# A change to a kernel

A Trainium2 kernel in raw Bass. Each change is traced through the code before it is run; then its result is given, and at the end why.

## The inputs

From the reference program:

~~~python
D_MODEL = 1024
BATCH = 1
SEQ = 256
DEPTH = 2
CHUNK = 128
EPS = 1e-6
A_GROUPS = 4
A_GROUP_DIM = 128
A_WIDTH = A_GROUPS * A_GROUP_DIM
B_HEADS = 4
B_KEY_DIM = 64
B_VAL_DIM = 128
B_QK_WIDTH = B_HEADS * B_KEY_DIM
B_V_WIDTH = B_HEADS * B_VAL_DIM
B_GATE_RANK = 16
B_GATE_NORMALIZER = 16.0
EVEN_SPLITS = (A_WIDTH, A_WIDTH, B_QK_WIDTH, B_QK_WIDTH, B_GATE_RANK, B_V_WIDTH, B_V_WIDTH)
EVEN_IN = sum(EVEN_SPLITS)
EVEN_MIX_WIDTH = A_WIDTH + B_V_WIDTH
C_HEADS = 16
C_HEAD_DIM = 64
C_WIDTH = C_HEADS * C_HEAD_DIM
ODD_SPLITS = (C_WIDTH, C_WIDTH, C_WIDTH, C_WIDTH, C_HEADS)
ODD_IN = sum(ODD_SPLITS)
D_FF_DENSE = 2816
N_EXPERTS = 8
TOP_K = 2
D_FF_EXPERT = 3584
N_EVEN = (DEPTH + 1) // 2
N_ODD = DEPTH // 2
GRID_W = 64
CTX_LEN = 256
ROPE_THETA = 10000.0
Q_BLOCK = 128
MLA_HEADS = 4
MLA_Q_RANK = 256
MLA_KV_RANK = 128
MLA_NOPE = 64
MLA_ROPE = 32
MLA_V = 64
DIFF_HEADS = 4
DIFF_QK = 32
DIFF_V = 2 * DIFF_QK
GQA_HEADS = 8
GQA_KV_HEADS = 2
GQA_DIM = 64
def setup_inputs(seed=0):
    out = dict(first_inputs(seed))
    for name, value in second_inputs(seed + 1).items():
        if name != "x":
            out[name + "_2"] = value
    return out
def setup_inputs(seed=0):
    import zlib
    import numpy as np
    out = dict(_drawn_inputs(seed))
    spreads = {}
    factors = {'even_ln_b': 3.379,
     'odd_q_g': 4.427,
     'odd_k_g': 4.613,
     'g_attn_pre_2': 2.837,
     'g_mla_q_2': 8.0,
     'g_mla_kv_2': 6.627,
     'lambda_q2_2': 4.157,
     'lambda_k2_2': 7.056,
     'g_diff_sub_2': 12.034,
     'g_gqa_q_2': 8.0,
     'g_gqa_k_2': 8.0,
     'g_ffn_post_2': 2.896,
     'lambda_q1_2': 4.005,
     'lambda_k1_2': 8.0}
    for name, (base, spread) in spreads.items():
        noise = np.random.default_rng([zlib.crc32(name.encode()), seed]).standard_normal(out[name].shape)
        drawn = base * np.exp(spread * noise) if base else spread * noise
        out[name] = __import__('jax').numpy.asarray(drawn.astype(out[name].dtype))
    for name, factor in factors.items():
        out[name] = (out[name] * factor).astype(out[name].dtype)
    return out
~~~

## The kernel

This version passes the check below. Parts that the changes do not touch are left out, as marked.

~~~python
from contextlib import ExitStack
import numpy as np
import concourse.bass as bass
from concourse import mybir
ALU = mybir.AluOpType
ACT = mybir.ActivationFunctionType
AX = mybir.AxisListType
# ... lines 8 to 13 stand in the diff
T = 256
CHUNK = 128
# ... lines 16 to 19 left out
SUB = 32
C_HEADS = 16
# ... lines 22 to 29 stand in the diff
MLA_SCALE = 96.0 ** -0.5
DIFF_SCALE = 32.0 ** -0.5
LAMBDA_INIT = [0.8 - 0.6 * float(np.exp(-0.3 * l)) for l in range(2)]
RING = 6
# ... lines 34 to 40 stand in the diff
for _name, _count in SECTIONS:
    START[_name] = _n
# ... lines 43 to 61 left out
TOTAL = sum(n for _, n in stream_order())
VEC = {}
# ... lines 64 to 75 left out
MAT = {}
_n = 0
# ... lines 78 to 84 stand in the diff
class Seen:
    def __init__(self):
# ... lines 87 to 92 left out
def build(nc, w_packs, vecs, mats, x_t, ctx_t, w_s_t, b_s_row, ln_g_row, ln_b_row, gate_up, out_t):
    with ExitStack() as stack:
        def sb(name, shape, dt=F32):
            return stack.enter_context(nc.sbuf_tensor(name, shape, dt))
        made = {}
        def ev(name):
            if name not in made:
                made[name] = stack.enter_context(nc.semaphore(name))
            return made[name]
# ... lines 102 to 104 left out
        lat = sb("lat", [P, KT, T])
        con = sb("con", [P, KT, T])
        h_hi = sb("h_hi", [P, KT, T], F32R)
        h_lo = sb("h_lo", [P, KT, T], F32R)
        tmp = sb("tmp", [P, KT, T])
        sq = sb("sq", [P, KT, T])
# ... lines 111 to 116 left out
        logit, sg, prod = (logit_sg[:, n * 2 * T:(n + 1) * 2 * T].rearrange("p (a t) -> p a t", t=T) for n in range(3))
        f_hi = sb("f_hi", [P, 2, T], F32R)
        f_lo = sb("f_lo", [P, 2, T], F32R)
        mod = sb("mod", [P, 2, N_ADA, 2])
        gains = sb("gains", [P, 2, 4, KT, 2])
        small = sb("small", [P, 64])
        cond_s = sb("cond_s", [P, KT, 2])
# ... lines 124 to 129 stand in the diff
            return vec[:, a:a + n] if j is None else vec[:, a + j:a + j + 1]
        def M(name):
            a, n = MAT[name]
            return mat[:, a:a + n]
        at = [0]
        def part(*shape, start=None):
# ... lines 136 to 148 left out
        U = part(4, T, start=0)
# ... lines 150 to 154 left out
        OG = part(4, T)
# ... lines 156 to 172 left out
        OO = part(8, T)
        OC = part(T)
        ONC = part(T)
# ... lines 176 to 184 stand in the diff
        VM = part(4, 256)
        VD = part(4, 256)
# ... lines 187 to 190 left out
        ZR = part(8, T)
        KPE = part(T)
# ... lines 193 to 198 stand in the diff
        def odd_heads():
# ... lines 200 to 279 left out
        def _(pe):
# ... lines 281 to 283 left out
            def mm3(out, a_hi, a_lo, first, last, w_slot, cols, swap=False, check=False):
                hi, lo = w_hi[:, w_slot, cols], w_lo[:, w_slot, cols]
                for n, (x, y) in enumerate(((hi, a_hi), (hi, a_lo), (lo, a_hi))):
                    if swap:
                        x, y = y, x
                    ins = pe.matmul(out, x, y, start=first and n == 0, stop=last and n == 2, skip_group_check=check)
                return ins
# ... lines 291 to 309 left out
            def lin_all_read():
                pe.wait_ge(ev("lin_read"), lin[0])
# ... lines 312 to 315 left out
                    ins = pe.matmul(half(6, 0), M("ones"), sq[:, k, :], start=k == 0, stop=k == tiles - 1)
# ... lines 317 to 330 left out
                def down(s, par, p, first=False, last=False):
                    pe.wait_ge(lo_done, p + 1)
                    pe.wait_ge(ev("act_ready"), up_base + s + 1)
                    slot = (base + par[1]) % RING
                    for m in range(KT):
                        ins = mm3(half(m // 2, m % 2), f_hi[:, par[0], :], f_lo[:, par[0], :],
                                  first and m % 2 == 0, last, slot, slice(m * P, (m + 1) * P), check=True)
                    ins.then_inc(pack_used, 1)
# ... lines 339 to 349 left out
            def attention(kind):
# ... lines 351 to 369 left out
                def turn(u):
# ... lines 371 to 377 left out
                def values(i):
                    hd = heads[i]
                    bank, row, w = hd["out"]
# ... lines 381 to 399 left out
                seen.next(ev("exp_done"), len(units))
# ... lines 401 to 406 stand in the diff
                    pe.wait_ge(ev("ada_row"), g - 2)
                for q in range(4):
                    pe.wait_ge(lo_done, p + q + 1)
# ... lines 410 to 413 left out
                    ins.then_inc(pack_used, 1)
# ... lines 415 to 502 left out
                linear()
# ... lines 504 to 520 stand in the diff
                    only_kv = l == 1 and stream == "context"
                    norm_sum()
# ... lines 523 to 536 left out
                    pe.wait_ge(lo_done, pos[0] + 1)
# ... lines 538 to 583 left out
        def _(act):
# ... lines 585 to 588 left out
            def A(out, in_, func, **kw):
                return act.activation(out, in_, func, **kw)
            def step(ins):
                steps[0] += 1
                ins.then_inc(ev("act_step"), 1)
            def settle():
                act.wait_ge(ev("act_step"), steps[0])
            def wait(name, n=1):
                act.wait_ge(ev(name), seen.next(ev(name), n))
            def split_at(p, slot, turn, reuse):
                act.wait_ge(raw_in[slot], 16 * turn + 16)
                if reuse:
                    act.wait_ge(pack_used, p - RING + 1)
                    act.wait_ge(lo_done, p - RING + 1)
                A(w_hi[:, slot, :], raw[:, slot, :], ACT.Copy).then_inc(hi_done, 1)
            def split_to(p):
                while nsplit[0] < min(p, TOTAL):
                    n = nsplit[0]
                    split_at(n, n % RING, n // RING, n >= RING)
                    nsplit[0] += 1
# ... lines 609 to 645 left out
            def ffn(n_steps):
# ... lines 647 to 662 left out
                last = p0 + 3 * n_steps >= TOTAL
                head, tail = 2, 4 if last else 0
# ... lines 665 to 674 left out
            def attention(kind):
                heads, n_keys = heads_and_keys(kind)
                for u in range(2 * len(heads) + 1):
                    if u < 2 * len(heads):
                        n = n_keys(u % 2) * P
                        wait("max_ready")
                        src = logit[:, u % 2, 0:n] if kind == "odd" else psum[u % 2][:, 0:n]
                        A(prob[:, u % 2, 0:n], src, ACT.Exp, bias=small[:, 8 + u % 2:9 + u % 2],
                          accum_out=small[:, 10 + u % 2:11 + u % 2]).then_inc(ev("exp_done"), 1)
                    if u >= 1:
# ... lines 685 to 690 left out
                        out = prob_t[:, i % 2, :].rearrange("p (s t) -> p s t", t=T)[:, 0:ns, c * P:(c + 1) * P]
# ... lines 692 to 697 stand in the diff
            def ada_row(g, j):
                act.wait_ge(pack_used, g * 4 + 4)
                if not isinstance(g, int) or g >= 3:
                    act.wait_ge(ev("ada_turned"), g - 2)
                A(ada_rows[0:2, j, :], psum[4 + j][0:2, :], ACT.Copy).then_inc(ev("ada_row"), 1)
# ... lines 703 to 713 left out
            A(small[:, 4:8], psum[6][:, 0:4], ACT.Exp).then_inc(ev("lam_exp"), 1)
# ... lines 715 to 776 left out
            A(OF[0:C_HEADS], OF[0:C_HEADS], ACT.Identity, bias=V("forget_bias")[0:C_HEADS]).then_inc(ev("f_ready"), 1)
# ... lines 778 to 780 left out
            A(ONC[0:C_HEADS], ONC[0:C_HEADS], ACT.Ln, bias=V("one")[0:C_HEADS]).then_inc(ev("softplus_ready"), 1)
            for which, x in enumerate((OQ, OK)):
# ... lines 783 to 786 left out
                for b in range(4):
                    step(A(sq[:, 2 * b:2 * b + 2, :], psum[b][:, :].rearrange("p (a t) -> p a t", a=2), ACT.Ln,
                           scale=1.0 if which == 0 else 1.0 / 64, bias=V("eps64") if which == 0 else V("eps")))
                settle()
                A(sq[:], sq[:], ACT.Exp, scale=-0.5).then_inc(ev("rs_ready"), 1)
# ... lines 792 to 794 left out
            wait("x_ready")
            norm(lat, lambda k: V("zero"))
# ... lines 797 to 803 stand in the diff
                for s, (stream, x) in enumerate((("context", con), ("latents", lat))):
# ... lines 805 to 807 left out
                    if (l, s) == (0, 0):
                        act.wait_ge(ev("con_in"), 16)
                        wait("x_ready")
# ... lines 811 to 883 left out
        def _(v):
# ... lines 885 to 889 left out
            def step(ins):
                steps[0] += 1
                ins.then_inc(ev("dve_step"), 1)
            def settle():
                v.wait_ge(ev("dve_step"), steps[0])
            def link(ins):
                step(ins)
                settle()
            def wait(name, n=1):
                v.wait_ge(ev(name), seen.next(ev(name), n))
            def split_at(p, slot, reuse):
                v.wait_ge(hi_done, p + 1)
                if reuse:
                    v.wait_ge(pack_used, p - RING + 1)
                v.tensor_tensor(w_lo[:, slot, :], raw[:, slot, :], w_hi[:, slot, :].bitcast(F32), ALU.subtract)\
                    .then_inc(lo_done, 1)
            def split_to(p):
                while nsplit[0] < min(p, TOTAL):
                    n = nsplit[0]
                    split_at(n, n % RING, n >= RING)
                    nsplit[0] += 1
            def norm(x, gain, shift=None, out=None):
# ... lines 912 to 922 left out
                for k in range(KT):
                    wait("h_hi_ready")
                    v.scalar_tensor_tensor(h_lo[:, k, :], tmp[:, k, :], shift(k), h_hi[:, k, :].bitcast(F32), ALU.add,
                                           ALU.subtract).then_inc(ev("h_ready"), 1)
# ... lines 927 to 935 left out
            def add_linears(x):
                for m in range(KT):
                    split_to(2 * N_ADA + npos[0] + AHEAD)
                    npos[0] += 1
                    v.wait_ge(pack_used, 2 * N_ADA + npos[0])
                    b = 4 + nlin[0] % 2
                    nlin[0] += 1
# ... lines 943 to 962 stand in the diff
                        .then_inc(ev("act_ready"), 1)
                    for j in range(3):
                        p = p0 + off + j
# ... lines 966 to 990 stand in the diff
                link(v.scalar_tensor_tensor(out, x, 0.0, t, ALU.min, ALU.subtract))
            def attention(kind, pair_done):
# ... lines 993 to 998 left out
                for u in range(total + 3):
                    if u < total:
# ... lines 1001 to 1003 left out
                        src = psum[u % 2][:, 0:n]
                        if kind == "odd":
# ... lines 1006 to 1011 left out
                            src = logit[:, c, 0:n]
# ... lines 1013 to 1059 left out
            v.tensor_tensor(WS, WS, M("mask01").unsqueeze(1).to_broadcast([P, 4, P]), ALU.mult).then_inc(ev("ws_ready"), 1)
# ... lines 1061 to 1142 left out
            def add_down():
                v.wait_ge(pack_used, 2 * N_ADA + npos[0])
                for b in range(4):
                    step(v.tensor_tensor(lat[:, 2 * b:2 * b + 2, :], lat[:, 2 * b:2 * b + 2, :],
                                         psum[b][:, :].rearrange("p (a t) -> p a t", a=2), ALU.add))
                settle()
                v.sem_inc(ev("x_ready"), 1)
# ... lines 1150 to 1160 left out
            v.scalar_tensor_tensor(OK, OK, V("odd_k_g"), sq[:], ALU.mult, ALU.mult).then_inc(ev("qk_ready"), 1)
            def odd_pair(hd):
                t = hd["tile"]
                v.tensor_tensor(tmp[:, t, :], half(hd["out"][0], 0), OO[:, t, :], ALU.mult).then_inc(ev("pair_read"), 1)
            attention("odd", odd_pair)
            v.wait_ge(ev("pair_read"), seen.next(ev("pair_read"), 8))
            def hand_on():
                for k in range(KT):
                    v.sem_inc(ev("scaled"), 1)
# ... lines 1170 to 1181 left out
            v.tensor_tensor(small[:, 24:26].unsqueeze(2), top[:, :, 1:2], top[:, :, 0:1], ALU.subtract).then_inc(ev("top_diff"), 1)
            wait("top_exp")
# ... lines 1184 to 1204 stand in the diff
                for s, (stream, x) in enumerate((("context", con), ("latents", lat))):
                    only_kv = l == 1 and stream == "context"
# ... lines 1207 to 1217 left out
                    v.sem_inc(ev("latents_normed"), 1)
# ... lines 1219 to 1258 left out
                    v.sem_inc(ev("diff_ready"), 1)
# ... lines 1260 to 1263 left out
                    def post(which):
                        norm(ZR, lambda k: gains[:, l, which, k, col:col + 1])
                        link(v.tensor_tensor(x[:], x[:], tmp[:], ALU.add))
                        v.sem_inc(ev("x_ready"), 1)
# ... lines 1268 to 1271 left out
            v.sem_inc(ev("out_ready"), 1)
def _column_packs(w):
    k, n = w.shape
    pad = -n % P
    if pad:
        w = np.concatenate([w, np.zeros((k, pad), w.dtype)], axis=1)
    return w.reshape(KT, P, -1, P).transpose(2, 1, 0, 3).reshape(-1, P, PACK)
# ... lines 1279 to 1298 stand in the diff
        packs[START[name]:START[name] + values.shape[0]] = values
# ... lines 1300 to 1308 left out
    put("odd_o", _column_packs(a["odd_w_o"][0]))
    put("router", _column_packs(a["odd_router"][0]))
# ... lines 1311 to 1317 stand in the diff
        ckv, kpe = kva[:, :128], kva[:, 128:]
        kpe = np.concatenate([np.zeros((D, 64), w.dtype), kpe], axis=1)
# ... lines 1320 to 1327 left out
def _vectors(a):
    vec = np.zeros((P, N_VEC), np.float32)
    def put(name, values):
        at, n = VEC[name]
        values = np.asarray(values).reshape(-1)
        rows = values.size // n
        vec[0:rows, at:at + n] = values.reshape(n, rows).T
# ... lines 1335 to 1344 left out
    put("odd_q_g", np.tile(a["odd_q_g"][0], 2))
    put("odd_k_g", np.tile(a["odd_k_g"][0], 2))
# ... lines 1347 to 1356 left out
def _matrices():
    mat = np.zeros((P, N_MAT), np.float32)
    def put(name, values):
        at, n = MAT[name]
        mat[0:values.shape[0], at:at + values.shape[1]] = values
# ... lines 1362 to 1368 left out
    for name, dim, first in (("mla", 32, 64), ("diff", 32, 0), ("gqa", 64, 0)):
# ... lines 1370 to 1384 left out
        put("sin_" + name, sin)
    pick = np.zeros((N_EXP, N_EXP * P))
# ... lines 1387 to 1393 stand in the diff
    return np.ascontiguousarray(x.T.reshape(KT, P, T).transpose(1, 0, 2)).reshape(P, KT * T)
# ... lines 1395 to 1417 left out
~~~

## The check

Each version is built for the chip and then run in the instruction-level simulator with its race detector on. The run must end, and the outputs must be finite and agree with the reference within bounds. A version can fail by a data race, a semaphore race, a deadlock, NaN or inf, wrong values, a read of memory that it has not written, or a refusal by the build. The simulator fills memory that was never written with NaN and refuses most reads of bytes that still belong to an earlier tile.

## Change 1, to the kernel above

~~~diff
--- before.py
+++ after.py
@@ -8,6 +8,7 @@
 F32 = mybir.dt.float32
 F32R = mybir.dt.float32r
 U32 = mybir.dt.uint32
+I32 = mybir.dt.int32
 P = 128
 D = 1024
 KT = D // P
@@ -22,8 +23,9 @@
 FF = 2816
 FF_STEPS = FF // P
 N_EXP, FF_EXP = 8, 3584
-EXP_STEPS = FF_EXP // P
-MOE_STEPS = N_EXP * EXP_STEPS
+WIDE = 512
+GROUPS = FF_EXP // WIDE
+EXP_PACKS = 12 * GROUPS
 GRID_W = 64
 ROPE_THETA = 10000.0
 MLA_QK = 96
@@ -34,7 +36,7 @@
 AHEAD = 5
 N_EVEN_IN, N_ODD_IN, N_IN, N_IN_KV, N_ADA = 21, 33, 16, 8, 48
 SECTIONS = [("ada0", N_ADA), ("ada1", N_ADA), ("even_in", N_EVEN_IN), ("even_o", 8), ("even_ffn", 3 * FF_STEPS),
-            ("odd_in", N_ODD_IN), ("odd_o", 8), ("router", 1), ("moe", 3 * MOE_STEPS)]
+            ("odd_in", N_ODD_IN), ("odd_o", 8), ("router", 1), ("moe", N_EXP * EXP_PACKS)]
 for _l in range(2):
     SECTIONS += [(f"in{_l}", N_IN), (f"kvb{_l}", 1), (f"qb{_l}", 1), (f"out{_l}", 8), (f"ffn{_l}", 3 * FF_STEPS)]
 START, _n = {}, 0
@@ -78,7 +80,7 @@
 for _name, _count in [("ident", P), ("ones", P), ("block64", P), ("mask01", P), ("mask_add", P),
                       ("rot_mla", P), ("rot_diff", P), ("rot_gqa", P),
                       ("cos_mla", T), ("sin_mla", T), ("cos_diff", T), ("sin_diff", T), ("cos_gqa", T),
-                      ("sin_gqa", T), ("pick", N_EXP * P), ("iota", N_EXP), ("head_id", C_HEADS)]:
+                      ("sin_gqa", T), ("pick", N_EXP * P), ("iota", P), ("head_id", C_HEADS)]:
     MAT[_name] = (_n, _count)
     _n += _count
 N_MAT = _n
@@ -124,6 +126,8 @@
         ada_rows = logit_sg[0:2, :].rearrange("p (g c) -> p g c", c=512)
         neg_lam = sb("neg_lam", [P, 2])
         g_sub = sb("g_sub", [P, 2])
+        choice_t = sb("choice_t", [P, T], F32R)
+        fullest = sb("fullest", [P, 2], I32)
         arena = sb("arena", [P, 11264])
         def V(name, j=None):
             a, n = VEC[name]
@@ -176,9 +180,15 @@
         OF = part(T)
         GB = part(8, T, start=0)
         RL = part(2, P, start=2048)
-        GATE = part(2, N_EXP)
+        GATE = part(2, N_EXP + 1)
+        SLOT = part(2, N_EXP + 1)
+        SEL = part(2, N_EXP)
         GATE2 = part(2, N_EXP)
         GT = part(T)
+        HT = part(2, D)
+        CHOICE = part(2, P)
+        CUR_SLOT, CUR_GATE = small[:, 48:50], small[:, 50:52]
+        SLOT_GATE = small[:, 52:53]
         KM = part(4, 2 * T, start=0)
         KD2 = part(2, 2 * T)
         KG = part(2 * T)
@@ -193,6 +203,14 @@
         psum = [stack.enter_context(nc.psum_tensor(f"bank{b}", [P, 512], F32)) for b in range(8)]
         def half(b, j):
             return psum[b][:, j * T:(j + 1) * T]
+        SG_WIDE = sg.rearrange("p a t -> p (a t)")
+        PROD_WIDE = prod.rearrange("p a t -> p (a t)")
+        F_HI, F_LO = (f[:].rearrange("p a t -> p (a t)").rearrange("p (j s) -> p j s", s=P) for f in (f_hi, f_lo))
+        X_HI, X_LO = h_hi[:, :, 0:P], h_lo[:, :, 0:P]
+        Y_HI, Y_LO = h_hi[:, :, P:2 * P], h_lo[:, :, P:2 * P]
+        SCATTER_BANKS = (5, 6, 7, 4)
+        def group_at(g):
+            return 0 if g == 0 else 12 * g - 4
         raw_in = [ev(f"raw_in{j}") for j in range(RING)]
         hi_done, lo_done, pack_used = ev("hi_done"), ev("lo_done"), ev("pack_used")
         block = stack.enter_context(nc.Block())
@@ -401,6 +419,127 @@
                 seen.next(ev("prob_ready"), len(units))
                 seen.next(ev("prob_t_ready"), len(units))
                 seen.next(ev("pair_read"), sum(h["last"] for h in heads))
+            def sparse_experts(base):
+                def up(bank, p, at):
+                    for q in range(4):
+                        pe.wait_ge(lo_done, p + (q + 1))
+                        for t in range(2):
+                            k = 2 * q + t
+                            ins = mm3(psum[bank][:, :], X_HI[:, k, :], X_LO[:, k, :], k == 0, k == KT - 1, (at + q) % RING,
+                                      slice(t * WIDE, (t + 1) * WIDE), swap=True)
+                        ins.then_inc(pack_used, 1)
+                def ups(g, p, at):
+                    pe.wait_ge(ev("m_silu"), g)
+                    up(0, p, at)
+                def turn(g):
+                    pe.wait_ge(ev("m_prod"), g + 1)
+                    for j in range(4):
+                        ins = pe.transpose(psum[4][:, j * P:(j + 1) * P], PROD_WIDE[:, j * P:(j + 1) * P], M("ident"))
+                    ins.then_inc(ev("m_turned"), 1)
+                def down(g, p, at, first, last):
+                    pe.wait_ge(ev("m_split"), g + 1)
+                    for q in range(4):
+                        pe.wait_ge(lo_done, p + (q + 1))
+                        for c in range(2):
+                            ins = mm3(psum[2 + c][:, :], F_HI[:, q, :], F_LO[:, q, :], first and q == 0, last and q == 3,
+                                      (at + q) % RING, slice(c * 512, (c + 1) * 512), swap=True)
+                        ins.then_inc(pack_used, 1)
+                def gather(n):
+                    pe.wait_ge(ev("m_choice"), n + 1)
+                    for k in range(KT):
+                        for t in range(2):
+                            ins = pe.matmul(psum[5 + k // 4][:, (k % 4) * P:(k % 4 + 1) * P], HT[:, t, k * P:(k + 1) * P],
+                                            CHOICE[:, t, :], start=t == 0, stop=t == 1)
+                    ins.then_inc(ev("m_gathered"), 1)
+                def scatter(n):
+                    pe.wait_ge(ev("m_y_split"), n + 1)
+                    pe.wait_ge(ev("m_choice_t"), n + 1)
+                    for m in range(KT):
+                        out = half(SCATTER_BANKS[m // 2], m % 2)
+                        pe.matmul(out, Y_HI[:, m, :], choice_t[:], start=True, stop=False)
+                        ins = pe.matmul(out, Y_LO[:, m, :], choice_t[:], start=False, stop=True)
+                    ins.then_inc(ev("m_scattered"), 1)
+                for t in range(2):
+                    for k in range(KT):
+                        ins = pe.transpose(psum[2 * t + k // 4][:, (k % 4) * P:(k % 4 + 1) * P], tmp[:, k, t * P:(t + 1) * P],
+                                           M("ident"))
+                ins.then_inc(ev("m_h_turned"), 1)
+                pe.wait_ge(ev("m_h_t"), 1)
+                gather(0)
+                with pe.Fori(0, N_EXP) as e:
+                    p = e * EXP_PACKS + base
+                    g = e * GROUPS
+                    pe.wait_ge(ev("m_x_split"), e + 1)
+                    ups(g, p, base)
+                    up(1, p + 4, base + 4)
+                    scatter(e)
+                    at = base + group_at(1)
+                    ups(g + 1, p + group_at(1), at)
+                    pe.wait_ge(ev("m_added"), e + 1)
+                    turn(g)
+                    up(1, p + (group_at(1) + 4), at + 4)
+                    down(g, p + (group_at(1) + 8), at + 8, True, False)
+                    for t in range(2):
+                        pe.transpose(psum[7][:, t * P:(t + 1) * P], CHOICE[:, t, :], M("ident"))
+                    for t in range(2):
+                        ins = pe.matmul(psum[7][:, T:T + 1], CHOICE[:, t, :], CUR_GATE[:, t:t + 1], start=t == 0, stop=t == 1)
+                    ins.then_inc(ev("m_choice_turned"), 1)
+                    with pe.Fori(0, GROUPS - 2) as i:
+                        at = base + group_at(2)
+                        p2 = e * EXP_PACKS + i * 12 + at
+                        g2 = e * GROUPS + i
+                        ups(g2 + 2, p2, at)
+                        turn(g2 + 1)
+                        up(1, p2 + 4, at + 4)
+                        down(g2 + 1, p2 + 8, at + 8, False, False)
+                    gather(e + 1)
+                    turn(g + (GROUPS - 1))
+                    down(g + (GROUPS - 1), p + (EXP_PACKS - 4), base + EXP_PACKS - 4, False, True)
+                scatter(N_EXP)
+            def dense_experts(base):
+                for t in range(2):
+                    ins = pe.transpose(psum[7][0:N_EXP, t * P:(t + 1) * P], GATE[:, t, 0:N_EXP], M("ident"))
+                ins.then_inc(ev("gates_turned"), 1)
+                pe.wait_ge(ev("gt_ready"), 1)
+                for e in range(N_EXP):
+                    ins = pe.matmul(half(e // 2, e % 2), M("pick")[0:N_EXP, e * P:(e + 1) * P], GT[0:N_EXP, :], start=True, stop=True)
+                ins.then_inc(ev("gates_spread"), 1)
+                def up(bank, p, at):
+                    for q in range(4):
+                        pe.wait_ge(lo_done, p + (q + 1))
+                        for t in range(2):
+                            k = 2 * q + t
+                            for j in range(4):
+                                ins = mm3(half(bank + j // 2, j % 2), h_hi[:, k, :], h_lo[:, k, :], k == 0 and j % 2 == 0,
+                                          k == KT - 1, (at + q) % RING, slice(t * WIDE + j * P, t * WIDE + (j + 1) * P), check=True)
+                        ins.then_inc(pack_used, 1)
+                def ups(g, p, at):
+                    pe.wait_ge(ev("d_prod"), g)
+                    up(4, p, at)
+                    up(6, p + 4, at + 4)
+                def down(g, p, at, first=False, last=False):
+                    for q in range(4):
+                        if q % 2 == 0:
+                            pe.wait_ge(ev("d_split"), g * 2 + (q // 2 + 1))
+                        pe.wait_ge(lo_done, p + (q + 1))
+                        for m in range(KT):
+                            ins = mm3(half(m // 2, m % 2), f_hi[:, q % 2, :], f_lo[:, q % 2, :], first and q == 0 and m % 2 == 0,
+                                      last and q == 3, (at + q) % RING, slice(m * P, (m + 1) * P), check=True)
+                        ins.then_inc(pack_used, 1)
+                with pe.Fori(0, N_EXP) as e:
+                    p = e * EXP_PACKS + base
+                    g = e * GROUPS
+                    ups(g, p, base)
+                    ups(g + 1, p + group_at(1), base + group_at(1))
+                    pe.wait_ge(ev("d_added"), e + 1)
+                    down(g, p + (group_at(1) + 8), base + group_at(1) + 8, first=True)
+                    with pe.Fori(0, GROUPS - 2) as i:
+                        at = base + group_at(2)
+                        p2 = e * EXP_PACKS + i * 12 + at
+                        g2 = e * GROUPS + i
+                        ups(g2 + 2, p2, at)
+                        down(g2 + 1, p2 + 8, at + 8)
+                    down(g + (GROUPS - 1), p + (EXP_PACKS - 4), base + EXP_PACKS - 4, last=True)
             pe.wait_ge(ev("cond_ready"), seen.next(ev("cond_ready")))
             def ada(g, j, p):
                 if not isinstance(g, int) or g >= 3:
@@ -504,17 +643,21 @@
             norm_sum()
             pe.wait_ge(ev("h_ready"), seen.next(ev("h_ready"), KT))
             linear(tokens=True)
-            pe.wait_ge(ev("gates_ready"), 1)
+            lin_all_read()
+            pe.wait_ge(ev("chosen"), 1)
+            pe.matmul(psum[7][:, 0:N_EXP], M("mask01"), SEL[:, 0, :], start=True, stop=True)
+            pe.matmul(psum[7][:, 8:8 + N_EXP], M("ones"), SEL[:, 0, :], start=True, stop=False)
+            pe.matmul(psum[7][:, 8:8 + N_EXP], M("mask01"), SEL[:, 1, :], start=False, stop=True)
             for t in range(2):
-                ins = pe.transpose(psum[7][0:N_EXP, t * P:(t + 1) * P], GATE[:, t, :], M("ident"))
-            ins.then_inc(ev("gates_turned"), 1)
-            pe.wait_ge(ev("gt_ready"), 1)
-            for e in range(N_EXP):
-                ins = pe.matmul(half(e // 2, e % 2), M("pick")[0:N_EXP, e * P:(e + 1) * P], GT[0:N_EXP, :], start=True, stop=True)
-            ins.then_inc(ev("gates_spread"), 1)
-            pe.wait_ge(ev("gb_ready"), 1)
-            lin_all_read()
-            ffn(MOE_STEPS)
+                ins = pe.matmul(psum[7][:, 16:16 + N_EXP], M("ones"), SEL[:, t, :], start=t == 0, stop=t == 1)
+            ins.then_inc(ev("slots_counted"), 1)
+            pe.wait_ge(ev("routed"), 1)
+            n = pe.value_load(fullest[0:1, 0:1], min_val=0, max_val=T)
+            with pe.If(n > P):
+                dense_experts(pos[0])
+            with pe.Else():
+                sparse_experts(pos[0])
+            pos[0] += N_EXP * EXP_PACKS
             norm_sum()
             for l in range(2):
                 for stream in ("context", "latents"):
@@ -692,6 +835,73 @@
                         A(out, psum[2 + v % 2][:, 0:ns * P].rearrange("p (s t) -> p s t", t=P), ACT.Copy)\
                             .then_inc(ev("prob_t_ready"), 1)
                 seen.next(ev("value_done"), len(heads))
+            def experts(sparse):
+                base = 2 * N_ADA + nlin_pos[0]
+                class Ahead:
+                    n = AHEAD
+                def split(n, e, i=None):
+                    while Ahead.n < n:
+                        c = base + Ahead.n
+                        p, turn = e * EXP_PACKS + c, e * (EXP_PACKS // RING) + c // RING
+                        if i is not None:
+                            p, turn = i * 12 + p, i * (12 // RING) + turn
+                        split_at(p, c % RING, turn, True)
+                        Ahead.n += 1
+                def silu(g, p):
+                    act.wait_ge(pack_used, p + 4)
+                    if sparse:
+                        act.wait_ge(ev("m_prod"), g)
+                        A(SG_WIDE, psum[0][:, :], ACT.Silu).then_inc(ev("m_silu"), 1)
+                    else:
+                        A(sq[:, 0:2, :], psum[4][:, :].rearrange("p (a t) -> p a t", a=2), ACT.Silu)
+                        A(sq[:, 2:4, :], psum[5][:, :].rearrange("p (a t) -> p a t", a=2), ACT.Silu).then_inc(ev("d_silu"), 1)
+                def high(g):
+                    if sparse:
+                        act.wait_ge(ev("m_turned"), g + 1)
+                        A(F_HI, psum[4][:, :].rearrange("p (j s) -> p j s", s=P), ACT.Copy).then_inc(ev("m_f_hi"), 1)
+                def gathered(n):
+                    act.wait_ge(ev("m_gathered"), n + 1)
+                    for c in range(2):
+                        ins = A(X_HI[:, 4 * c:4 * c + 4, :], psum[5 + c][:, :].rearrange("p (k s) -> p k s", s=P), ACT.Copy)
+                    ins.then_inc(ev("m_x_hi"), 1)
+                if sparse:
+                    act.wait_ge(ev("m_h_turned"), 1)
+                    for c in range(2):
+                        ins = A(HT[:, 0, c * 512:(c + 1) * 512], psum[c][:, :], ACT.Copy)
+                    ins.then_inc(ev("m_h_t0"), 1)
+                    gathered(0)
+                with act.Fori(0, N_EXP) as e:
+                    Ahead.n = AHEAD
+                    for n in (0, 1):
+                        at = group_at(n)
+                        split(at + 4 + AHEAD, e)
+                        silu(e * GROUPS + n, e * EXP_PACKS + (base + at))
+                        if n:
+                            high(e * GROUPS)
+                        split(at + 8 + AHEAD, e)
+                    split(group_at(2) + AHEAD, e)
+                    if sparse:
+                        act.wait_ge(ev("m_choice_turned"), e + 1)
+                        A(choice_t[:], half(7, 0), ACT.Copy)
+                        A(SLOT_GATE, psum[7][:, T:T + 1], ACT.Copy).then_inc(ev("m_choice_t"), 1)
+                    with act.Fori(0, GROUPS - 2) as i:
+                        at = group_at(2)
+                        split(at + 4 + AHEAD, e, i)
+                        silu(e * GROUPS + i + 2, e * EXP_PACKS + i * 12 + (base + at))
+                        high(e * GROUPS + i + 1)
+                        split(at + 12 + AHEAD, e, i)
+                    Ahead.n = group_at(GROUPS) + AHEAD
+                    if sparse:
+                        gathered(e + 1)
+                        high(e * GROUPS + (GROUPS - 1))
+                    split(EXP_PACKS + AHEAD, e)
+                    if sparse:
+                        act.wait_ge(pack_used, e * EXP_PACKS + (base + EXP_PACKS))
+                        act.wait_ge(ev("m_choice_t"), e + 2)
+                        for c in range(2):
+                            ins = A(Y_HI[:, 4 * c:4 * c + 4, :], psum[2 + c][:, :].rearrange("p (k s) -> p k s", s=P), ACT.Copy,
+                                    scale=SLOT_GATE)
+                        ins.then_inc(ev("m_y_hi"), 1)
             act.wait_ge(ev("vec_in"), 16)
             A(cond_s[:].rearrange("p k s -> p (k s)"), V("cond"), ACT.Silu).then_inc(ev("cond_silu"), 1)
             split_to(RING)
@@ -797,7 +1007,15 @@
             tm(RL)
             wait("top_diff")
             A(small[:, 24:26], small[:, 24:26], ACT.Exp).then_inc(ev("top_exp"), 1)
-            ffn(MOE_STEPS)
+            split_to(2 * N_ADA + nlin_pos[0] + AHEAD)
+            act.wait_ge(ev("routed"), 1)
+            n = act.value_load(fullest[0:1, 0:1], min_val=0, max_val=T)
+            with act.If(n > P):
+                experts(sparse=False)
+            with act.Else():
+                experts(sparse=True)
+            nlin_pos[0] += N_EXP * EXP_PACKS
+            nsplit[0] += N_EXP * EXP_PACKS
             wait("x_ready")
             norm(lat)
             for l in range(2):
@@ -943,20 +1161,17 @@
                     v.tensor_tensor(x[:, m, :], x[:, m, :], half(b, 0), ALU.add).then_inc(ev("lin_read"), 1)
                 v.wait_ge(ev("lin_read"), nlin[0])
                 v.sem_inc(ev("x_ready"), 1)
-            def ffn(n_steps, gated=False):
+            def ffn(n_steps):
                 base = seen.now(ev("silu_done"))
                 start = 2 * N_ADA + npos[0]
                 split_to(2 * N_ADA + npos[0] + AHEAD)
                 p0 = nsplit[0]
-                def one(s, par, off, it, e=None):
+                def one(s, par, off, it):
                     v.wait_ge(ev("silu_done"), base + s + 1)
                     if not isinstance(s, int) or base + s >= 2:
                         v.wait_ge(pack_used, s * 3 + (start - 1))
                     v.tensor_tensor(prod[:, par, :], sg[:, par, :], half(4 + par, 1), ALU.mult).then_inc(ev("prod_done"), 1)
                     v.wait_ge(ev("prod_done"), base + s + 1)
-                    if e is not None:
-                        v.tensor_tensor(prod[:, par, :], prod[:, par, :], GB[:, e, :], ALU.mult).then_inc(ev("gated"), 1)
-                        v.wait_ge(ev("gated"), base - FF_STEPS + s + 1)
                     v.tensor_copy(f_hi[:, par, :], prod[:, par, :]).then_inc(ev("f_hi_done"), 1)
                     v.wait_ge(ev("f_hi_done"), base + s + 1)
                     v.tensor_tensor(f_lo[:, par, :], prod[:, par, :], f_hi[:, par, :].bitcast(F32), ALU.subtract)\
@@ -966,25 +1181,160 @@
                         if isinstance(s, int) and p >= TOTAL:
                             continue
                         split_at(p if it is None else it * RING + p, p % RING, True)
-                if gated:
-                    with v.Fori(0, N_EXP) as e:
-                        with v.Fori(0, EXP_STEPS // 2) as i:
-                            for j in range(2):
-                                it = e * (EXP_STEPS // 2) + i
-                                one(it * 2 + j, j, 3 * j, it, e)
-                else:
-                    last = p0 + 3 * n_steps >= TOTAL
-                    head, tail = 2, 4 if last else 0
-                    for s in range(head):
-                        one(s, s % 2, 3 * s, None)
-                    with v.Fori(0, (n_steps - head - tail) // 2) as i:
-                        for j in range(2):
-                            one(i * 2 + (head + j), j, 3 * (head + j), i)
-                    for s in range(n_steps - tail, n_steps):
-                        one(s, s % 2, 3 * s, None)
+                last = p0 + 3 * n_steps >= TOTAL
+                head, tail = 2, 4 if last else 0
+                for s in range(head):
+                    one(s, s % 2, 3 * s, None)
+                with v.Fori(0, (n_steps - head - tail) // 2) as i:
+                    for j in range(2):
+                        one(i * 2 + (head + j), j, 3 * (head + j), i)
+                for s in range(n_steps - tail, n_steps):
+                    one(s, s % 2, 3 * s, None)
                 seen.next(ev("silu_done"), n_steps)
                 nsplit[0] = min(p0 + 3 * n_steps, TOTAL)
                 npos[0] += 3 * n_steps
+            def experts(sparse):
+                base = 2 * N_ADA + npos[0]
+                class Ahead:
+                    n = AHEAD
+                def split(n, e, i=None):
+                    while Ahead.n < n:
+                        c = base + Ahead.n
+                        split_at(e * EXP_PACKS + c if i is None else e * EXP_PACKS + i * 12 + c, c % RING, True)
+                        Ahead.n += 1
+                def product(g, p):
+                    v.wait_ge(ev("m_silu"), g + 1)
+                    v.wait_ge(pack_used, p)
+                    v.tensor_tensor(PROD_WIDE, SG_WIDE, psum[1][:, :], ALU.mult).then_inc(ev("m_prod"), 1)
+                def product_all(g, p, e):
+                    v.wait_ge(ev("d_silu"), g + 1)
+                    v.wait_ge(pack_used, p)
+                    v.wait_ge(ev("d_split"), g * 2)
+                    for b in range(2):
+                        ins = v.tensor_tensor(sq[:, 4 + 2 * b:6 + 2 * b, :], sq[:, 2 * b:2 * b + 2, :],
+                                              psum[6 + b][:, :].rearrange("p (a t) -> p a t", a=2), ALU.mult)
+                        ins.then_inc(ev("d_mul"), 1)
+                    v.wait_ge(ev("d_mul"), g * 2 + 2)
+                    v.tensor_tensor(sq[:, 4:8, :], sq[:, 4:8, :], GB[:, bass.ds(e, 1), :].to_broadcast([P, 4, T]), ALU.mult)\
+                        .then_inc(ev("d_prod"), 1)
+                def pair_parts(g, n):
+                    v.wait_ge(ev("d_prod"), g + 1)
+                    src = sq[:, 4 + 2 * n:6 + 2 * n, :]
+                    v.tensor_copy(f_hi[:], src).then_inc(ev("d_f_hi"), 1)
+                    v.wait_ge(ev("d_f_hi"), g * 2 + (n + 1))
+                    v.tensor_tensor(f_lo[:], src, f_hi[:].bitcast(F32), ALU.subtract).then_inc(ev("d_split"), 1)
+                def low(g):
+                    v.wait_ge(ev("m_f_hi"), g + 1)
+                    v.tensor_tensor(F_LO, psum[4][:, :].rearrange("p (j s) -> p j s", s=P), F_HI.bitcast(F32), ALU.subtract)\
+                        .then_inc(ev("m_split"), 1)
+                def choose(n):
+                    v.tensor_copy(CUR_SLOT.unsqueeze(2), SLOT[:, :, bass.ds(n, 1)]).then_inc(ev("m_columns"), 1)
+                    v.tensor_copy(CUR_GATE.unsqueeze(2), GATE[:, :, bass.ds(n, 1)]).then_inc(ev("m_columns"), 1)
+                    v.wait_ge(ev("m_columns"), n * 2 + 2)
+                    for t in range(2):
+                        ins = v.tensor_scalar(CHOICE[:, t, :], M("iota"), CUR_SLOT[:, t:t + 1], None, ALU.is_equal)
+                    ins.then_inc(ev("m_choice"), 1)
+                def gathered(n):
+                    v.wait_ge(ev("m_x_hi"), n + 1)
+                    for c in range(2):
+                        ins = v.tensor_tensor(X_LO[:, 4 * c:4 * c + 4, :], psum[5 + c][:, :].rearrange("p (k s) -> p k s", s=P),
+                                              X_HI[:, 4 * c:4 * c + 4, :].bitcast(F32), ALU.subtract)
+                    ins.then_inc(ev("m_x_split"), 1)
+                def add(n):
+                    v.wait_ge(ev("m_scattered"), n + 1)
+                    for b in range(4):
+                        ins = v.tensor_tensor(lat[:, 2 * b:2 * b + 2, :], lat[:, 2 * b:2 * b + 2, :],
+                                              psum[SCATTER_BANKS[b]][:, :].rearrange("p (a t) -> p a t", a=2), ALU.add)
+                    ins.then_inc(ev("m_added"), 1)
+                def sparse_expert(e):
+                    g, p = e * GROUPS, e * EXP_PACKS + base
+                    split(8 + AHEAD, e)
+                    product(g, p + 8)
+                    add(e)
+                    at = group_at(1)
+                    split(at + 4 + AHEAD, e)
+                    low(g)
+                    split(at + 8 + AHEAD, e)
+                    product(g + 1, p + (at + 8))
+                    split(at + 12 + AHEAD, e)
+                    v.wait_ge(ev("m_choice_turned"), e + 1)
+                    choose(e + 1)
+                    with v.Fori(0, GROUPS - 2) as i:
+                        at = group_at(2)
+                        g2, p2 = e * GROUPS + i + 1, e * EXP_PACKS + i * 12 + (base + at + 8)
+                        split(at + 4 + AHEAD, e, i)
+                        low(g2)
+                        split(at + 8 + AHEAD, e, i)
+                        product(g2 + 1, p2)
+                        split(at + 12 + AHEAD, e, i)
+                    Ahead.n = group_at(GROUPS) + AHEAD
+                    gathered(e + 1)
+                    low(g + (GROUPS - 1))
+                    split(EXP_PACKS + AHEAD, e)
+                    v.wait_ge(ev("m_y_hi"), e + 1)
+                    for c in range(2):
+                        ins = v.scalar_tensor_tensor(Y_LO[:, 4 * c:4 * c + 4, :], psum[2 + c][:, :].rearrange("p (k s) -> p k s", s=P),
+                                                     SLOT_GATE, Y_HI[:, 4 * c:4 * c + 4, :].bitcast(F32), ALU.mult, ALU.subtract)
+                    ins.then_inc(ev("m_y_split"), 1)
+                def dense_expert(e):
+                    g, p = e * GROUPS, e * EXP_PACKS + base
+                    split(8 + AHEAD, e)
+                    product_all(g, p + 8, e)
+                    pair_parts(g, 0)
+                    def group(at, g, p, i=None):
+                        split(at + 10 + AHEAD, e, i)
+                        v.wait_ge(pack_used, p + 10)
+                        pair_parts(g - 1, 1)
+                        split(at + 12 + AHEAD, e, i)
+                        product_all(g, p + 12, e)
+                        pair_parts(g, 0)
+                    group(group_at(1), g + 1, p + group_at(1))
+                    with v.Fori(0, GROUPS - 2) as i:
+                        group(group_at(2), e * GROUPS + i + 2, e * EXP_PACKS + i * 12 + (base + group_at(2)), i)
+                    Ahead.n = group_at(GROUPS) + AHEAD
+                    split(EXP_PACKS - 2 + AHEAD, e)
+                    v.wait_ge(pack_used, p + (EXP_PACKS - 2))
+                    pair_parts(g + (GROUPS - 1), 1)
+                    split(EXP_PACKS + AHEAD, e)
+                    v.wait_ge(pack_used, p + EXP_PACKS)
+                    for b in range(4):
+                        ins = v.tensor_tensor(lat[:, 2 * b:2 * b + 2, :], lat[:, 2 * b:2 * b + 2, :],
+                                              psum[b][:, :].rearrange("p (a t) -> p a t", a=2), ALU.add)
+                    ins.then_inc(ev("d_added"), 1)
+                if sparse:
+                    v.wait_ge(ev("m_h_turned"), 1)
+                    for c in range(2):
+                        step(v.tensor_copy(HT[:, 1, c * 512:(c + 1) * 512], psum[2 + c][:, :]))
+                    settle()
+                    v.wait_ge(ev("m_h_t0"), 1)
+                    v.sem_inc(ev("m_h_t"), 1)
+                    choose(0)
+                    zero = V("zero")
+                    for a in (Y_HI, Y_LO):
+                        step(v.tensor_copy(a, zero.unsqueeze(2).to_broadcast([P, KT, P])))
+                    step(v.tensor_copy(choice_t[:], zero.to_broadcast([P, T])))
+                    settle()
+                    v.sem_inc(ev("m_y_split"), 1)
+                    v.sem_inc(ev("m_choice_t"), 1)
+                    gathered(0)
+                    with v.Fori(0, N_EXP) as e:
+                        Ahead.n = AHEAD
+                        sparse_expert(e)
+                    add(N_EXP)
+                    v.wait_ge(ev("m_added"), N_EXP + 1)
+                else:
+                    wait("gates_turned")
+                    link(v.tensor_copy(GT[0:N_EXP, :], psum[7][0:N_EXP, 0:T]))
+                    v.sem_inc(ev("gt_ready"), 1)
+                    wait("gates_spread")
+                    for b in range(4):
+                        step(v.tensor_copy(GB[:, 2 * b:2 * b + 2, :], psum[b][:, :].rearrange("p (a t) -> p a t", a=2)))
+                    settle()
+                    v.sem_inc(ev("d_added"), 1)
+                    with v.Fori(0, N_EXP) as e:
+                        Ahead.n = AHEAD
+                        dense_expert(e)
+                    v.wait_ge(ev("d_added"), N_EXP + 1)
             def log_sigmoid(x, t, out, n):
                 v.scalar_tensor_tensor(t, x, -1.0, x, ALU.mult, ALU.min).then_inc(ev("abs_ready"), 1)
                 wait("softplus_ready")
@@ -1184,21 +1534,33 @@
             link(v.tensor_scalar(small[:, 26:28], small[:, 24:26], 1.0, None, ALU.add))
             link(v.reciprocal(small[:, 26:28], small[:, 26:28]))
             link(v.tensor_tensor(small[:, 28:30], small[:, 26:28], small[:, 24:26], ALU.mult))
+            link(v.memset(GATE, 0.0))
+            link(v.memset(SLOT, 0.0))
             for t in range(2):
-                link(v.tensor_scalar(GATE[:, t, :], M("iota"), small[:, 16 + 2 * t:17 + 2 * t], small[:, 26 + t:27 + t],
-                                     ALU.is_equal, ALU.mult))
-                link(v.tensor_scalar(GATE2[:, t, :], M("iota"), small[:, 17 + 2 * t:18 + 2 * t], small[:, 28 + t:29 + t],
-                                     ALU.is_equal, ALU.mult))
-            v.tensor_tensor(GATE, GATE, GATE2, ALU.add).then_inc(ev("gates_ready"), 1)
-            wait("gates_turned")
-            v.tensor_copy(GT[0:N_EXP, :], psum[7][0:N_EXP, 0:T]).then_inc(ev("gt_ready"), 1)
-            wait("gates_spread")
-            for b in range(4):
-                step(v.tensor_copy(GB[:, 2 * b:2 * b + 2, :], psum[b][:, :].rearrange("p (a t) -> p a t", a=2)))
+                first, second = (small[:, n + 2 * t:n + 1 + 2 * t] for n in (16, 17))
+                ids = M("iota")[:, 0:N_EXP]
+                step(v.tensor_scalar(GATE[:, t, 0:N_EXP], ids, first, small[:, 26 + t:27 + t], ALU.is_equal, ALU.mult))
+                step(v.tensor_scalar(GATE2[:, t, :], ids, second, small[:, 28 + t:29 + t], ALU.is_equal, ALU.mult))
+                link(v.tensor_scalar(SEL[:, t, :], ids, first, None, ALU.is_equal))
+                step(v.scalar_tensor_tensor(SEL[:, t, :], ids, second, SEL[:, t, :], ALU.is_equal, ALU.add))
             settle()
-            v.sem_inc(ev("gb_ready"), 1)
-            ffn(MOE_STEPS, gated=True)
-            add_down()
+            v.sem_inc(ev("chosen"), 1)
+            step(v.tensor_tensor(GATE[:, :, 0:N_EXP], GATE[:, :, 0:N_EXP], GATE2, ALU.add))
+            wait("slots_counted")
+            step(v.tensor_tensor(SLOT[:, :, 0:N_EXP], psum[7][:, 0:2 * N_EXP].rearrange("p (t n) -> p t n", t=2), SEL, ALU.mult))
+            link(v.tensor_reduce(small[:, 53:54], psum[7][:, 2 * N_EXP:3 * N_EXP], AX.X, ALU.max))
+            step(v.tensor_scalar(SLOT, SLOT, -1.0, None, ALU.add))
+            link(v.tensor_copy(fullest[:, 0:1], small[:, 53:54]))
+            v.sem_inc(ev("routed"), 1)
+            split_to(2 * N_ADA + npos[0] + AHEAD)
+            n = v.value_load(fullest[0:1, 0:1], min_val=0, max_val=T)
+            with v.If(n > P):
+                experts(sparse=False)
+            with v.Else():
+                experts(sparse=True)
+            npos[0] += N_EXP * EXP_PACKS
+            nsplit[0] += N_EXP * EXP_PACKS
+            v.sem_inc(ev("x_ready"), 1)
             norm(lat, lambda k: V("g_final", k), out=lat)
             v.sem_inc(ev("x_ready"), 1)
             for l in range(2):
@@ -1279,20 +1641,22 @@
 def _wide_packs(w):
     return w.reshape(4, 2, P, -1, 512).transpose(3, 0, 2, 1, 4).reshape(-1, P, PACK)
 def _fill_ffn(out, w1, w3, w2):
-    up = [[a.reshape(-1, KT, P, a.shape[-1] // P, P) for a in (w1, w3)]][0]
-    n_exp, per = up[0].shape[0], up[0].shape[3]
-    n = n_exp * per
-    dest = out.reshape(-1, P, KT, P)
-    for w in range(2):
-        for e in range(n_exp):
-            src = up[w][e].transpose(2, 1, 0, 3)
-            for f in range(per):
-                s = e * per + f
-                at = w if s == 0 else 3 * s - 1 + w
-                dest[at] = src[f]
+    n = w2.shape[0] // P
+    for w, a in enumerate((w1, w3)):
+        packs = _column_packs(a)
+        for s in range(n):
+            out[w if s == 0 else 3 * s - 1 + w] = packs[s]
+    for s in range(n):
+        out[3 * s + 4 if s < n - 1 else 3 * n - 1] = w2[s * P:(s + 1) * P]
+def _fill_expert(out, w1, w3, w2):
+    ups = [_wide_packs(a) for a in (w1, w3)]
     rows = w2.reshape(-1, P, D)
-    for s in range(n):
-        out[3 * s + 4 if s < n - 1 else 3 * n - 1] = rows[s]
+    for g in range(GROUPS):
+        at = 0 if g == 0 else 12 * g - 4
+        for w in range(2):
+            out[at + 4 * w:at + 4 * w + 4] = ups[w][4 * g:4 * g + 4]
+        down = 12 * g + 16 if g < GROUPS - 1 else EXP_PACKS - 4
+        out[down:down + 4] = rows[4 * g:4 * g + 4]
 def _weight_packs(a):
     packs = np.zeros((N_PACKS, P, PACK), np.float32)
     def put(name, values):
@@ -1311,7 +1675,9 @@
     def ffn(name, w1, w3, w2):
         _fill_ffn(packs[START[name]:START[name] + COUNT[name]], w1, w3, w2)
     ffn("even_ffn", a["even_ffn_w1"][0], a["even_ffn_w3"][0], a["even_ffn_w2"][0])
-    ffn("moe", a["odd_exp_w1"][0], a["odd_exp_w3"][0], a["odd_exp_w2"][0])
+    for e in range(N_EXP):
+        _fill_expert(packs[START["moe"] + e * EXP_PACKS:START["moe"] + (e + 1) * EXP_PACKS],
+                     a["odd_exp_w1"][0, e], a["odd_exp_w3"][0, e], a["odd_exp_w2"][0, e])
     for l in range(2):
         w = a["w_in_2"][l]
         qa, kva, dq, dk, dv, gq, gk, gv = np.split(w, np.cumsum([256, 160, 256, 256, 256, 512, 128])[:7], axis=1)
@@ -1387,7 +1753,7 @@
     for e in range(N_EXP):
         pick[e, e * P:(e + 1) * P] = 1.0
     put("pick", pick)
-    put("iota", np.tile(np.arange(N_EXP), (P, 1)))
+    put("iota", np.tile(np.arange(P), (P, 1)))
     put("head_id", np.eye(C_HEADS))
     return mat
 def _feature_major(x):
~~~

### Trace

1. Hunks in order.
- Constants: `WIDE = 512`, `GROUPS = 7`, `EXP_PACKS = 84`. Section "moe" has 8 * 84 = 672 packs, as 3 * 224 before.
- `iota` grows from 8 to 128 columns. New buffers: `choice_t` (1 KiB per partition) and `fullest` (8 B).
- Arena: `GATE`, `SLOT`, `SEL`, `HT`, `CHOICE`. `small[:, 48:54]` gets new uses.
- PE: `sparse_experts`, `dense_experts`, slot counting in bank 7, and a branch on `fullest`.
- ACT: `experts(sparse)` and its branch.
- DVE: `ffn` loses gating. `experts(sparse)`, routing and the branch are added, using semaphores `m_*`, `d_*` and also `dve_step`.
- Host: `_fill_ffn`, `_fill_expert`, iota.

2. Arena sizes. RL ends at 2048 + 256 = 2304; GATE 18, SLOT 18, SEL 16, GATE2 16, GT 256, HT 2048 and CHOICE 256 end at 4932, under 11264. `small` has 64 columns and column 53 is the last new one. SBUF growth is about 1.5 KiB; the total cannot be formed.

3. Pack order. Does the host order match PE? Group 0 ups take 0..7, group 1 ups 8..15, down 0 takes `12*0+16` = 16..19, and PE uses `group_at(1) + 8` = 16. Group 2 is at 20, with down 1 at 28 on both sides. Group 6 is at 68, down 5 at 76, and down 6 at 80 = `EXP_PACKS - 4`. Slots agree because 84 and 12 are multiples of 6. Each wide pack holds k = 2q + t, which is the k of `up`.

4. Routing. Bank 7 receives columns 0:8, then 8:16, then 16:24. Does a later `start=True` damage an earlier result? The Trainium skill's PSUM page says it clears bits and not data over the bank. The group at 0:8 is finished, and 8:16 gets its second matmul before 16:24 starts, so the sums hold. DVE waits `slots_counted`, multiplies by SEL with one PSUM input, and its `link` on the reduce settles before SLOT is decremented. `fullest` is linked before `routed`, so all three `value_load` calls read finished bytes. Column 8 of SLOT becomes -1 and matches no iota entry.

5. Split lookahead. On entry `split_to(... + AHEAD)` leaves five packs split. ACT splits 5..8 (pack 8 needs 3 used), runs silu at 4 used, then splits to 12 (7 used). DVE splits to 12 likewise. PE can use 0..7 with no product, so this progresses. In the middle trips the start is 25 + 12i and the end 37 + 12i; after five trips it is 85 = `group_at(7) + 5`. The end is 89, i.e. 5 in the next expert. Counts agree.

6. Sparse banks. Banks 5, 6, 7, 4 of `scatter(e)` are read by `add(e)`, and PE waits `m_added` at e + 1 before `turn` writes bank 4 and before bank 7 is reused. `gather(e+1)` overwrites 5 and 6 only after that. Bank 2/3 readers end before `m_y_split`, which `scatter` waits for before the next first `down`. X is rewritten only after `m_gathered`, which PE issues after all ups. These orders close.

7. Entry into the DVE branches. What happens to the Python counters when both arms are traced but only one runs? `step` does `steps[0] += 1` as the code is traced, and `settle` emits `v.wait_ge(ev("dve_step"), steps[0])`. Call S the value before `v.If(n > P)`. The true arm is traced first with `experts(sparse=False)`: `link(v.tensor_copy(GT...))` makes S + 1, and four `step` calls for GB make S + 5. Nothing restores `steps[0]` there or between `v.If` and `v.Else`.

8. The else arm is traced next with `experts(sparse=True)`. Two `step` calls for HT bring the counter to S + 7, and `settle()` emits a wait for `dve_step` >= S + 7. At run time the first arm was skipped, so the semaphore stands at S + 2 after those copies. All `dve_step` increments come from DVE's `step`, and DVE is the engine standing at the wait. The missing five never come.

9. Does the other arm escape? With n > 128, the dense arm's own waits (S + 1, S + 5) are met. The else arm then raises the Python counter by 2 + 3 = 5, to S + 10, while the semaphore holds S + 5. The later `post` uses `link(v.tensor_tensor(x[:], x[:], tmp[:], ALU.add))`, whose wait is five too high. So this arm stops too, later.

10. Could the elided lines 885 to 889 change this? They stand before `step`, where `steps` is presumably made. The printed `step` and `settle` show a plain running total, and both arms and the code between them are printed in full. ACT's `experts` calls no `step`, and PE has none, so the mismatch is DVE's alone.

11. Consequence in the sparse arm. DVE never reaches `v.sem_inc(ev("m_h_t"), 1)`. PE stands at `pe.wait_ge(ev("m_h_t"), 1)`. ACT, after HT copies, stands at `m_gathered`. All compute engines stop.

12. Faults before that point. HT copies wait `m_h_turned`; bank 0..3 transposes follow `routed` and read `tmp` after `h_ready`. HT halves written by ACT and DVE are disjoint. The new operands fit their engines: F32R with F32R in `scatter`, F32 with F32 in `gather`, and no GpSimd access. No earlier fault was found.

13. Weighing. The wait on a total that counts both arms is certain in whichever arm runs. No race or refusal is visible ahead of it. The forecast is a hang at the first `settle()` of the sparse arm, or at a later settle if the dense arm is taken.

Verdict before the run: it deadlocks (chance of passing: 4 in 100).

### Result

The version deadlocked.

~~~text
DeadlockException: Deadlock detected!
simulate(): machine quiescent with 7 timeline(s) still parked — deadlock:
  Core 0: DVE waits for an instruction of its own.
  The program has branches, so an instruction said to be still to come may never run.
  Core 0: DVE is stuck at I-15253 (EventSemaphore, just before kernel.py:1231): dve_step (Sem208) is 174 and must be >= 179. DVE I-15259 (TensorCopy, kernel.py:1314) would add 1, but comes 5 instructions after this wait, on the same engine; 246 more instructions would add to it.
  Core 0: PL is stuck at I-17662 (EventSemaphore): barrier_Pool_Activation_PE_DVE_SP_gather (Sem96) is 0 and must be >= 4. SP I-17659 (Drain, just after kernel.py:295) would add 1, but comes 60 instructions after I-17669, where SP is stuck; 3 more instructions would add to it.
  Core 0: SP is stuck at I-17669 (FusedRegOps, just before kernel.py:269): lo_done (Sem107) is 238 and must be >= 239. DVE I-15281 (TensorTensor, kernel.py:1122) would add 1, but comes 16 instructions after I-15253, where DVE is stuck; 165 more instructions would add to it.
  Core 0: PE is stuck at I-4724 (EventSemaphore, just before kernel.py:451): m_h_t (Sem160) is 0 and must be >= 1. DVE I-15253 (EventSemaphore, just before kernel.py:1231) would add 1, but DVE is stuck at it.
  Core 0: ACT is stuck at I-11552 (Activation, kernel.py:733): m_gathered (Sem162) is 0 and must be >= 1. PE I-4740 (Matmult, kernel.py:451) would add 1, but comes 16 instructions after I-4724, where PE is stuck; 1 more instruction would add to it.
~~~

## Trying a fix

Steps 7 and 8 found this fault. Sem208 `dve_step` is 174, which is S + 2 for S = 172, while the wait asks for 179 = S + 7; the five between are the skipped arm's. The repair must start both arms from S. Each adds five, so they also meet at S + 5.

~~~diff
--- before.py
+++ after.py
@@ -1555,7 +1555,9 @@
             split_to(2 * N_ADA + npos[0] + AHEAD)
             n = v.value_load(fullest[0:1, 0:1], min_val=0, max_val=T)
+            steps_before = steps[0]
             with v.If(n > P):
                 experts(sparse=False)
             with v.Else():
+                steps[0] = steps_before
                 experts(sparse=True)
             npos[0] += N_EXP * EXP_PACKS
~~~

The sparse arm now waits for S + 2 = 174 and then S + 5, both supplied by its own copies, and later `link` waits start from S + 5 after either arm. No instruction or buffer is added. The pack counts, the bank order of `sparse_experts` and the lookahead close when recounted, but none of that code has run past this wait, so a hidden race or wrong value remains the main risk. Chance of passing: 82 in 100.

The patched version passed the check.

The pass confirms that the sparse arm's waits now match `dve_step`, and that nothing which the hang hid fails the check on these inputs; the patched version was not run on a chip. The patch cures the fault: it adds no order and gives up no overlap. It relies on both arms adding five, which holds as printed but is not asserted. No run shown took the dense arm, so that arm rests on reading alone. No other printed branch has `step` calls in its arms.

## Why change 1 failed

A total kept in Python counts every `step` traced, while the semaphore counts only those that run. `settle()` is therefore sound only where both grow alike. That rule comes from the printed helpers and the runs bear it out. Before the change, the four GB `step` calls and their `settle()` stood on a path that always ran.

A chip would hang too: the Trainium skill's page on debugging hangs names unsatisfiable semaphore waits as a cause, and nothing else printed raises `dve_step`.

The trace in hindsight. The forecast was right, for the real cause. Steps 7 and 8 decided it, and step 11's stops of PE and ACT match the message. The arena sum of 4932, the 672 packs, the split bounds 25, 37, 85 and 89, and the five extra in each arm all recount correctly. Step 10 rested on left-out lines for where `steps` is made; the message's gap of five and the pass of the patched version bear it out. The result also settles which arm ran. Step 9's hang of the dense arm was not run. By the code, the patched version removes that second fault as well, since the total is S + 5 after either arm.

To carry over. When a run-time branch is added around code that waits on totals counted while tracing, check that each arm starts from the total before the branch and leaves the total and the semaphore equal, without counting the increments of the arm that is skipped.
